# A change to a kernel

A Trainium2 kernel in raw Bass. Each change is traced through the code before it is run; then its result is given, and at the end why.

## The inputs

From the reference program:

~~~python
D_MODEL = 1024
BATCH = 1
SEQ = 128
DEPTH = 1
DEC_BATCH = 1
DEC_SEQ = 128
PAST_LEN = 128
GRID_W = 64
D_S5 = 768
S5_H = 16
N_S5_GROUPS = D_S5 // S5_H
S5_STATE = 64
D_FNET = D_MODEL - D_S5
N_FNET_GROUPS = 4
FNET_GW = D_FNET // N_FNET_GROUPS
N_EXPERTS = 32
TOP_K = 4
D_FF = D_MODEL
SWIGLU_LIMIT = 7.0
SWIGLU_ALPHA = 1.702
RMS_EPS = 1e-6
DT_MIN = 1e-3
DT_MAX = 1e-1
POS_TEMP = 10000.0
kernel_name = 'hymba_s5_fnet_moe_diffusion_step'
_drawn_inputs = setup_inputs
def setup_inputs(seed: int = 0) -> dict:
    key = jax.random.key(seed)
    ks = jax.random.split(key, 32)
    f32 = jnp.float32
    def nrm(k, shape, scale):
        return scale * jax.random.normal(k, shape, f32)
    G, P, H, E, D = N_S5_GROUPS, S5_STATE, S5_H, N_EXPERTS, D_MODEL
    lam_im = jnp.broadcast_to(jnp.pi * jnp.arange(P, dtype=f32), (DEPTH, 2, G, P)) + nrm(ks[7], (DEPTH, 2, G, P), 0.01)
    return {
        'x_prompt': nrm(ks[0], (BATCH, SEQ, D), 1.0),
        'x_sample': nrm(ks[1], (DEC_BATCH, DEC_SEQ, D), 1.0),
        'c': nrm(ks[2], (DEC_BATCH, D), 1.0),
        'state_s5_re': nrm(ks[3], (DEC_BATCH, DEPTH, 2, G, P), 0.3),
        'state_s5_im': nrm(ks[4], (DEC_BATCH, DEPTH, 2, G, P), 0.3),
        'c_ctx': nrm(ks[5], (D,), 1.0),
        'w_ada': nrm(ks[6], (DEPTH, D, 6 * D), D ** -0.5),
        'b_ada': nrm(ks[8], (DEPTH, 6 * D), 0.01),
        'norm1_g': 1.0 + nrm(ks[9], (DEPTH, D), 0.02),
        'w_in': nrm(ks[10], (DEPTH, D, D), D ** -0.5),
        's5_lam_re': -0.5 + nrm(ks[11], (DEPTH, 2, G, P), 0.01),
        's5_lam_im': lam_im,
        's5_log_dt': jax.random.uniform(ks[12], (DEPTH, 2, G), f32, math.log(DT_MIN), math.log(DT_MAX)),
        's5_b_re': nrm(ks[13], (DEPTH, 2, G, P, H), (2 * H) ** -0.5),
        's5_b_im': nrm(ks[14], (DEPTH, 2, G, P, H), (2 * H) ** -0.5),
        's5_c_re': nrm(ks[15], (DEPTH, 2, G, H, P), (2 * P) ** -0.5),
        's5_c_im': nrm(ks[16], (DEPTH, 2, G, H, P), (2 * P) ** -0.5),
        's5_d': nrm(ks[17], (DEPTH, D_S5), 1.0),
        's5_w_glu': nrm(ks[18], (DEPTH, D_S5, D_S5), D_S5 ** -0.5),
        'w_fnet': nrm(ks[19], (DEPTH, N_FNET_GROUPS, FNET_GW, FNET_GW), FNET_GW ** -0.5),
        'w_out': nrm(ks[20], (DEPTH, D, D), D ** -0.5),
        'norm2_g': 1.0 + nrm(ks[21], (DEPTH, D), 0.02),
        'w_router': nrm(ks[22], (DEPTH, D, E), D ** -0.5),
        'b_router': nrm(ks[23], (DEPTH, E), 0.01),
        'w_gate': nrm(ks[24], (DEPTH, E, D, D_FF), D ** -0.5),
        'b_gate': nrm(ks[25], (DEPTH, E, D_FF), 0.01),
        'w_up': nrm(ks[26], (DEPTH, E, D, D_FF), D ** -0.5),
        'b_up': nrm(ks[27], (DEPTH, E, D_FF), 0.01),
        'w_down': nrm(ks[28], (DEPTH, E, D_FF, D), D_FF ** -0.5),
        'b_down': nrm(ks[29], (DEPTH, E, D), 0.01),
        'norm_f_g': 1.0 + nrm(ks[30], (D,), 0.02),
    }
def setup_inputs(seed=0):
    import zlib
    import numpy as np
    out = dict(_drawn_inputs(seed))
    spreads = {}
    factors = {'s5_lam_re': 3.835,
     'b_router': 3.139,
     'b_gate': 8.0,
     'b_up': 8.0,
     'b_down': 8.0,
     'norm_f_g': 2.764}
    for name, (base, spread) in spreads.items():
        noise = np.random.default_rng([zlib.crc32(name.encode()), seed]).standard_normal(out[name].shape)
        drawn = base * np.exp(spread * noise) if base else spread * noise
        out[name] = __import__('jax').numpy.asarray(drawn.astype(out[name].dtype))
    for name, factor in factors.items():
        out[name] = (out[name] * factor).astype(out[name].dtype)
    return out
~~~

## The kernel

This version passes the check below. Parts that the changes do not touch are left out, as marked.

~~~python
import math
from contextlib import ExitStack
import numpy as np
import concourse.bass as bass
from concourse import mybir
F32 = mybir.dt.float32
BF16 = mybir.dt.bfloat16
I32 = mybir.dt.int32
ALU = mybir.AluOpType
ACT = mybir.ActivationFunctionType
AX = mybir.AxisListType
P = 128
D = 1024
L = 128
# ... lines 15 to 24 left out
NE = 32
SL_ = 32
NR = NE + 4 * 2 * L // SL_
NRT = NR + 1
HALF = 512
QU = D // 4
MODW = 256
EPS = 1e-6
# ... lines 33 to 39 left out
_C = {}
# ... lines 41 to 43 left out
    _C[_n] = (_w, _w + _k)
    _w += _k
CW = _w
# ... lines 47 to 60 left out
    tt = CH * (r % NC) + r // NC
# ... lines 62 to 69 left out
    put("eye", np.tile(np.eye(NE), (4, 1)))
# ... lines 71 to 120 left out
def build(nc, cst_d, pos_d, x_d, params_d, b_d, c_d, rows_d, skip_d, w_ada, w_in5, w_inf, w_glu, w_out, biases, w_router,
          b_router, w_gate, w_up, w_down, norm_f_g, y_prompt, y_sample, new_re, new_im):
    ctx = ExitStack()
    with ctx:
        BASE = 128 + SCRATCH
        SLOT = 4 * D * 4
        RING = BASE
# ... lines 128 to 133 left out
        X_OFF = RING + 11 * SLOT
# ... lines 135 to 141 left out
        HOME = (((9, 10), (5, 6), (3, 4)), ((7, 8), (1, 2), (11, 0)))
# ... lines 143 to 161 left out
        rb = at("rb", RING, [P, 3, D])
        h_mid = at("h_mid", RING + 12288, [P, D])
# ... lines 164 to 169 left out
        x_tok = at("x_tok", X_OFF, [P, 2, D])
# ... lines 171 to 184 left out
        CO = F_OFF + 8192 + 6144
        cst = at("cst", CO, [P, CW])
        CB = CO + _C["triu"][0] * 4
        otmp = at("otmp", CO + _C["ccbd"][0] * 4, [P, HALF])
        selT = at("selT", CB, [P, 2 * P])
        Xs = at("Xs", CB + 1024, [P, QU])
        XT = at("XT", CB + 2048, [P, 2, P])
        sel = at("sel", CB + 3072, [P, 2, SL_])
        selw = at("selw", CB + 3328, [P, 2, 4, SL_])
        selb = at("selb", CB + 4352, [96, SL_], BF16)
        MD = CO + CW * 4
# ... lines 196 to 201 left out
        ys = at("ys", MD + 4096, [P, QU])
# ... lines 203 to 207 left out
        GA = MD + 6 * MODW * 4
# ... lines 209 to 211 left out
        lg = at("lg", GA, [P, 2, NE])
        m8 = at("m8", GA + 256, [P, 2, 8])
        gt = at("gt", GA + 320, [P, 2, NE])
        eq = [at("eq0", GA + 576, [P, 2, NE])]
        ex = at("ex", GA + 1088, [P, 2, NE])
        rank = at("rank", GA + 1344, [P, 2, NE])
        comb = at("comb", GA + 1600, [P, 2, NE])
        r1c = at("r1c", GA + 1856, [P, 8])
        cnt = at("cnt", GA + 1888, [NE, 8])
        cmp = at("cmp", GA + 1920, [NE, 68])
        tbl = at("tbl", GA + 2208, [1, 168], I32)
        brt_f = at("brt_f", GA + 3008, [1, 68])
        full_rounds = at("full_rounds", GA + 3296, [NE, 8])
        rsm = at("rsm", GA + 3328, [P, 2, 2])
        cs = at("cs", GA + 3584, [P, 46])
        ss = at("ss", GA + 3584 + 192, [P, 8])
# ... lines 228 to 232 left out
        gfs = at("gfs", RING + HOME[0][0][0] * SLOT, [P, D])
        yo = at("yo", RING + SLOT, [P, 2, D])
        sq_end = at("sq_end", RING + SLOT + 8192, [P, 4, HALF])
        def C(name, rows=slice(None)):
            a, b = _C[name]
            return cst[rows, a:b]
        ps = ctx.enter_context(nc.psum_tensor("ps", [P, 8, HALF], F32))
        mods_dram = nc.dram_tensor("mod_rows_kept", [2, 3, D], F32, kind="Internal").ap()
        S = {}
        def sem(name):
            if name not in S:
                S[name] = ctx.enter_context(nc.semaphore(name))
            return S[name]
        N_T = 10
        NB = 5
# ... lines 248 to 251 left out
        first, bank_of, turn_of, uses = {}, [], [], [0] * 8
        for n_, k_ in STAGES:
            first[n_] = len(bank_of)
            for i_ in range(k_ if isinstance(k_, int) else len(k_)):
                b_ = len(bank_of) % NB if isinstance(k_, int) else k_[i_]
# ... lines 257 to 260 left out
        bank_drained = [sem(f"bank_drained{b}") for b in range(8)]
        def bank(stage, i=0):
            return ps[:, bank_of[first[stage] + i], :]
        def claim(pe, stage, i=0):
            n = first[stage] + i
            if turn_of[n]:
                pe.wait_ge(bank_drained[bank_of[n]], turn_of[n])
            return bank(stage, i)
# ... lines 269 to 271 left out
        def drained(ins, stage, i=0):
            ins.then_inc(bank_drained[bank_of[first[stage] + i]], 1)
        def emptied(eng, stage, i=0):
            n = first[stage] + i
            eng.wait_ge(bank_drained[bank_of[n]], turn_of[n] + 1)
        OUT = [[ps[:, dq, tau * QU:(tau + 1) * QU] for dq in range(4)] for tau in range(2)]
        def out_half(h):
            return ps[:, 2 * h:2 * h + 2, :].rearrange("p q (t c) -> p q t c", t=2)
        pG, pU, pX, pY = (ps[:, b, 0:QU] for b in (4, 5, 6, 7))
        pA, pS, pT = (ps[:, b, QU:2 * QU] for b in (4, 5, 6))
# ... lines 282 to 303 left out
        def store_tokens(eng, j):
            for s, t in ((0, y_prompt), (1, y_sample)):
                rows, tau = tok_rows(j, s)
                eng.dma_start(t[0].rearrange("(c j) d -> j c d", j=CH)[j], yo[rows, tau, :]).then_inc(sem("y_out"), 16)
        W3 = (w_gate, w_up, w_down)
        UNITS = ("gate", "up", "down", "down_end")
        LAST = NE // 2 - 1
        last_in = [sem(f"last_expert_row{k}_in") for k in range(4)]
        unit_in = [[sem(f"{turn}_expert_{u}_in") for u in UNITS] for turn in ("even", "odd")]
# ... lines 313 to 330 left out
        def _(sp):
            def load(dst, src, s):
                sp.dma_start(dst, src).then_inc(sem(s), 16)
            def early(unit):
                h, turn = early_home[unit], early_turn[unit]
                if turn:
                    sp.wait_ge(early_used[h], turn)
# ... lines 338 to 388 left out
            def load_matrix(w, turn, m):
                a, b = HOME[turn][m]
                sp.dma_start(pairs[a][:, :, :].rearrange("p k c -> p (k c)"), whole(w)).then_inc(unit_in[turn][m], 16)
            def load_half(w, turn, b):
                sp.dma_start(ring[HOME[turn][2][b]][:, :, :].rearrange("p k c -> p (k c)"), half(w, b))\
                    .then_inc(unit_in[turn][2 + b], 16)
# ... lines 395 to 401 left out
            for b in range(4):
                load(rb[32 * b:32 * b + 32, :, :].rearrange("p n d -> p (n d)"),
                     mods_dram[b % 2:b % 2 + 1, 0:3, :].rearrange("s j d -> s (j d)").broadcast_to([32, 3 * D]), "rb_in")
# ... lines 405 to 407 left out
            sp.wait_ge(bank_full, first["zT"] + 3)
            prefetch(0, 1)
            sp.wait_ge(sem("yc_ready"), 3)
            prefetch(0, 2)
            prefetch(1, 0)
# ... lines 413 to 422 stand in the diff
            sp.wait_ge(sem("tables"), 1)
            with sp.Fori(1, LAST) as pair:
                for turn in range(2):
                    e = 2 * pair + turn
                    done = rounds_before(e - 1)
                    for m in range(2):
                        sp.wait_ge(unit_used[m], done)
                        load_matrix(W3[m][0, bass.ds(e, 1)].rearrange("e f c -> (e f) c"), turn, m)
                    down = w_down[0, bass.ds(e, 1)].rearrange("e f c -> (e f) c")
                    if turn == 0:
                        sp.wait_ge(unit_used[3], done)
                        load_matrix(down, turn, 2)
# ... lines 435 to 457 left out
            sp.wait_ge(sem("y_ready"), 1)
# ... lines 459 to 480 left out
        def _(pool):
# ... lines 482 to 487 left out
            for g2 in range(2):
                r0 = 64 * g2 + 32
                pool.tensor_tensor(KK[r0:r0 + 16, 0, :, :], KK[r0:r0 + 16, 0, :, :], skip[r0:r0 + 16, :, :], ALU.add)\
# ... lines 491 to 498 left out
            pool.tensor_tensor(mod[:, 4 * MODW:5 * MODW], mod[:, 4 * MODW:5 * MODW], gains[:, 1, :], ALU.mult)\
                .then_inc(sem("gs2_ready"), 1)
            pool.wait_ge(sem("mT_ready"), 1)
            for s in range(2):
                pool.tensor_tensor(wrs[:, :, s, :], wrt[:, :, :], modT2[:, 1, :, s].unsqueeze(2).broadcast_to([P, KD, NE]),
# ... lines 504 to 515 stand in the diff
                    pool.tensor_tensor(by_k, natural(h_mid[:, h]), natural(rb[:, 1, h]), ALU.add)\
                        .then_inc(sem("h2_ready"), 1)
        @block.tensor
        def _(pe):
            ident = C("ident")
            def tr(out, src):
                k = src.shape[0]
                return pe.transpose(out, src, ident[0:k, 0:k])
            def full(ins):
                ins.then_inc(bank_full, 1)
            def mod_half(j, b_):
                out = mod_bank(j)
                w = early_wait(pe, (j, b_))
                for k in range(4):
                    kk = 4 * b_ + k
                    for q in range(4):
                        ins = pe.matmul(out[32 * q:32 * q + 32, :], cs[:, 2 * kk:2 * kk + 32],
                                        w[:, k, q * MODW:(q + 1) * MODW], start=(kk == 0), stop=(kk == 7 and j < 2),
                                        skip_group_check=True)
                ins.then_inc(early_used[early_home[j, b_]], 1)
                if b_ == 0:
                    return
                if j < 2:
                    pe.wait_ge(early_used[early_home[j, b_]], early_turn[j, b_] + 1)
# ... lines 540 to 608 left out
            pe.wait_ge(bank_drained[6], 1)
# ... lines 610 to 696 left out
            turn_rows(ps[:, 7, 256:512], 4).then_inc(sem("mT_full"), 1)
# ... lines 698 to 707 left out
            pe.matmul(ps[0:2, 6, 0:NE], C("ones", slice(0, 1))[:, 0:2], brt[:, :], start=False, stop=True,
                      skip_group_check=True).then_inc(sem("lgr_full"), 1)
# ... lines 710 to 758 left out
            pe.wait_ge(sem("x2_ready"), 2)
            for i in range(2):
                turn_x2(claim(pe, "xT0", i), 0, i)
            o3 = claim(pe, "o3")
# ... lines 763 to 765 left out
            b = claim(pe, "lg0")
            logits(b, 0, 0)
            full(logits(b, 0, 1))
            project_out(o3, 1, 1, range(2, 6), None, None)
            pe.wait_ge(sem("x2_ready"), 3)
            turn_x2(claim(pe, "xT1"), 1, 0)
            full(project_out(o3, 1, 1, range(6, 8), None, KD - 1))
# ... lines 773 to 787 stand in the diff
                    for dq in range(4):
                        ins = pe.matmul(pX[32 * dq:32 * dq + 32, :], sel[:, tau, :],
                                        h2[:, tau, dq * QU:(dq + 1) * QU], start=(tau == 0), stop=(tau == 1),
                                        skip_group_check=True)
                ins.then_inc(sem("gathered"), 1)
            def turn_x(r):
                pe.wait_ge(sem("Xs_ready"), r + 1)
# ... lines 795 to 808 stand in the diff
            pe.wait_ge(sem("h2_ready"), 4)
            gather(0)
            pe.wait_ge(sem("cmp_ready"), 1)
            b = claim(pe, "tb")
            pe.matmul(b[0:1, 0:NRT], C("ones", slice(0, NE))[:, 0:1], cmp[:, 0:NRT], start=True, stop=True)
            pe.matmul(b[0:1, NRT:2 * NRT], cnt[:, 1:2], cmp[:, 0:NRT], start=True, stop=True)
            pe.matmul(b[0:1, 2 * NRT + NE:2 * NRT + NE + 1], cnt[:, 1:2], C("ones", slice(0, NE))[:, 0:1], start=True, stop=True)
# ... lines 816 to 823 stand in the diff
                for tau in range(2):
                    for dq in range(4):
                        rows = slice(32 * dq, 32 * dq + 32)
# ... lines 827 to 833 stand in the diff
                    if m == 1:
                        pe.wait_ge(sem("selT_ready"), 2 * R + 2)
                    for fq in range(4):
                        pe.matmul(out[32 * fq:32 * fq + 32, :], selb[:, :], bias3[:, m, fq * QU:(fq + 1) * QU],
                                  start=True, stop=False, skip_group_check=True)
                    for k in range(KD):
                        if k == 0:
                            pe.wait_ge(unit_in[turn][m], 16 * pair + 16)
                        for fq in range(4):
                            ins = pe.matmul(out[32 * fq:32 * fq + 32, :], XT[:, k % 2, (k // 2) * 32:(k // 2) * 32 + 32],
                                            tile_of(turn, m, k)[:, fq * QU:(fq + 1) * QU], start=False,
# ... lines 845 to 850 stand in the diff
                    ins = pe.matmul(pY[32 * dq:32 * dq + 32, :], selb[:, :], bias3[:, 2, dq * QU:(dq + 1) * QU],
                                    start=True, stop=False, skip_group_check=True)
                ins.then_inc(sem("selb_free"), 1)
                pe.wait_ge(sem("act_ready"), R + 1)
                for n in range(2):
                    ins = tr(pA[:, n * P:(n + 1) * P], acts[:, n::2])
                ins.then_inc(sem("act_turned"), 1)
                turn_x(R + 1)
                pe.wait_ge(sem("selw_ready"), R + 1)
                for tau in range(2):
                    ins = tr(pS[:, tau * P:(tau + 1) * P], selw[:, tau, :, :].rearrange("p a b -> p (a b)"))
                ins.then_inc(sem("sel_turned"), 1)
                pe.wait_ge(sem("actT_ready"), R + 1)
                for k in range(KD):
                    if last and k > 3:
                        pe.wait_ge(last_in[k - 4], 16)
                    elif k == 0 or k == 4 and apart(turn, 2):
                        pe.wait_ge(unit_in[turn][2 + k // 4], 16 * pair + 16)
                    for dq in range(4):
                        ins = pe.matmul(pY[32 * dq:32 * dq + 32, :], actT[:, k % 2, (k // 2) * 32:(k // 2) * 32 + 32],
                                        tile_of(turn, 2, k)[:, dq * QU:(dq + 1) * QU], start=False, stop=(k == KD - 1),
                                        skip_group_check=True)
                    if k % 4 == 3:
                        ins.then_inc(unit_used[2 + k // 4], 1)
            for bb_ in range(8):
                if uses[bb_]:
# ... lines 877 to 883 stand in the diff
                        expert_round(R, pair, turn)
            with pe.Fori(round_start(NE - 2), round_start(NE - 1)) as R:
# ... lines 886 to 892 stand in the diff
                drained(act.copy(dst, src), stage, i)
                emptied(act, stage, i)
                act.sem_inc(sem(s), 1)
            act.wait_ge(sem("params_in"), 16)
            act.activation(sc[:, 1, :], PT[:, 192:240], ACT.Exp).then_inc(sem("dt_ready"), 1)
            act.wait_ge(sem("er_ready"), 1)
# ... lines 899 to 903 left out
            act.copy(P4[0:64, :, :, :], Ap[0:64, :, 3::-1, :]).then_inc(sem("P4_ready"), 1)
            act.copy(P4[64:128, :, :, :], Ap[64:128, :, 0:4, :]).then_inc(sem("P4_ready"), 1)
            copy_signal(cst[:, _C["ccbd"][0]:_C["ccbd"][0] + 512], filled(act, "m12"), "m12", 0, "m12_ready")
            act.copy(Aj[0:64, :, :, :], Ap[0:64, :, 1:5, :]).then_inc(sem("tables_laid"), 1)
            act.copy(Aj[64:128, :, :, :], Ap[64:128, :, 4:0:-1, :]).then_inc(sem("tables_laid"), 1)
# ... lines 909 to 912 left out
            act.copy(a4(0, 0), per_stream(Ap[:, 0, 4, :])).then_inc(sem("tables_laid"), 1)
            act.copy(a4(0, 1), per_stream(Ap[:, 0, 4, :])).then_inc(sem("tables_laid"), 1)
            act.copy(a4(1, 0), per_stream(Ap[:, 1, 4, :])).then_inc(sem("tables_laid"), 1)
            act.mul(a4(1, 1), per_stream(Ap[:, 1, 4, :]), -1.0).then_inc(sem("tables_laid"), 1)
            act.wait_ge(sem("pos_added"), 1)
            for tau in range(2):
                act.activation(h_tok[:, tau, :], x_tok[:, tau, :], ACT.Square, scale=D ** -0.5, accum_out=ss[:, tau:tau + 1])\
                    .then_inc(sem("ss_ready"), 1)
            act.wait_ge(sem("ss_ready"), 2)
            act.activation(ss[:, 4:6], ss[:, 0:2], ACT.Sqrt, bias=EPS).then_inc(sem("rms_ready"), 1)
            act.wait_ge(sem("rs_ready"), 1)
            for tau in range(2):
                act.mul(h_tok[:, tau, :], x_tok[:, tau, :], ss[:, 6 + tau:7 + tau]).then_inc(sem("h_ready"), 1)
            def gt_out(r, stage, i, at):
                b = filled(act, stage, i)
                drained(act.copy(GT[:, r, 4 * at:4 * at + 4, :], b.rearrange("p (k x) -> p k x", x=P)), stage, i)
# ... lines 929 to 934 left out
            for k in (0, 1, 4, 5):
                b = filled(act, "hT", k // 2)[:, (k % 2) * 256:(k % 2 + 1) * 256]
                for s in range(2):
                    act.activation(one_stream(hT[:, k, :], s), one_stream(b, s), ACT.Identity, scale=modT1[:, 0, k, s:s + 1],
                                   bias=modT1[:, 1, k, s:s + 1]).then_inc(sem("hT_act"), 1)
                if k % 2 == 1:
                    act.wait_ge(sem("hT_act"), 4 * (k // 4 + 1))
                    act.sem_inc(bank_drained[bank_of[first["hT"] + k // 2]], 1)
            def uc_halves(n):
                for tau in range(2):
                    b = filled(act, f"u{n}", tau)
                    uc_out(act.copy, b, tau, n, 0).then_inc(sem("uc_ready"), 1)
                    drained(uc_out(act.copy, b, tau, n, 1), f"u{n}", tau)
# ... lines 948 to 957 left out
            act.copy(bb[fwd, :, :, 0, :], gm[fwd, :, :, 3, :]).then_inc(sem("bb_laid"), 1)
            act.copy(bb[bwd, :, :, 1, :], gm[bwd, :, :, 0, :]).then_inc(sem("bb_laid"), 1)
            act.copy(bb[fwd, 0, :, 2, :], gm[fwd, 0, :, 3, :]).then_inc(sem("bb_laid"), 1)
            act.copy(bb[bwd, 0, :, 2, :], gm[bwd, 0, :, 0, :]).then_inc(sem("bb_laid"), 1)
            act.mul(bb[fwd, 1, :, 2, :], gm[fwd, 1, :, 3, :], -1.0).then_inc(sem("bb_laid"), 1)
            act.mul(bb[bwd, 1, :, 2, :], gm[bwd, 1, :, 0, :], -1.0).then_inc(sem("bb_laid"), 1)
# ... lines 964 to 969 left out
            for i in range(12):
                loc_out(act.copy, filled(act, "loc", i), i, 0).then_inc(sem("loc_ready_act"), 1)
# ... lines 972 to 983 left out
            def lay_states(t, halves=(0, 1)):
                act.wait_ge(sem("state"), t + 3)
                for d in halves:
                    state_rows(act.copy, t, d).then_inc(sem("states_laid"), 1)
# ... lines 988 to 1023 left out
            for kb in range(3):
                b = filled(act, "zT", kb)
                drained(zt_out(act.copy, b, kb), "zT", kb)
                emptied(act, "zT", kb)
                act.sem_inc(sem("zT_ready"), 1)
            act.copy(lgr[:, NE:NE + 2], C("eye", slice(0, 2))[:, 0:2]).then_inc(sem("lgr_ready"), 1)
            act.wait_ge(sem("lgr_full"), 1)
            act.copy(lgr[:, 0:NE], ps[0:2, 6, 0:NE]).then_inc(sem("lgr_ready"), 1)
            for i in range(3):
                if i == 2:
                    act.wait_ge(sem("lgc_full"), 1)
                    act.copy(lgc[:, :], ps[:, 6, 256:256 + NE + 2]).then_inc(sem("lgc_ready"), 1)
# ... lines 1036 to 1042 left out
            act.copy(gate2[0][:, :], b[:, 0:QU]).then_inc(sem("gate2_ready"), 1)
            drained(act.copy(gate2[1][:, :], b[:, QU:2 * QU]), "g2")
            emptied(act, "g2")
            act.sem_inc(sem("gate2_ready"), 1)
            act.activation(ss[:, 2:3], ss[:, 4:5], ACT.Sqrt)
# ... lines 1048 to 1051 left out
                                  fso[NP * g2:NP * g2 + NP, r, :].rearrange("k (d p) -> k d p", d=2))\
                        .then_inc(sem("state_out"), 16)
            def norm2(tau):
                act.wait_ge(sem("x2_ready"), 2 * tau + 2)
                act.activation(h2[:, tau, :], x_tok[:, tau, :], ACT.Square, scale=D ** -0.5, accum_out=ss[:, tau:tau + 1])\
                    .then_inc(sem("ss_ready"), 1)
# ... lines 1058 to 1066 stand in the diff
                b = filled(act, stage, n)
                copy_signal(hT[:, 4 * i:4 * i + 4, tau * P:(tau + 1) * P], b.rearrange("p (k x) -> p k x", x=P),
# ... lines 1069 to 1080 stand in the diff
                act.wait_ge(sem("gcl_ready"), R + 1)
                act.activation(sgm[:, :], gcl[:, :], ACT.Sigmoid, scale=1.702).then_inc(sem("sgm_ready"), 1)
                empty_x(R + 1)
                act.wait_ge(sem("sel_turned"), R + 1)
                for st in range(2):
                    act.activation(one_stream(selT[:, :], st), one_stream(pS, st), ACT.Identity,
# ... lines 1087 to 1104 stand in the diff
            act.wait_ge(sem("state_out"), 64)
        @block.vector
        def _(dve):
            n_ = [0]
            def link(ins):
                n_[0] += 1
                ins.then_inc(sem("dve_chain"), 1)
                dve.wait_ge(sem("dve_chain"), n_[0])
            def tt(o, a, b_, op):
                link(dve.tensor_tensor(o, a, b_, op))
# ... lines 1115 to 1186 left out
            dve.wait_ge(sem("rms_ready"), 1)
            link(dve.reciprocal(ss[:, 6:8], ss[:, 4:6]))
            dve.sem_inc(sem("rs_ready"), 1)
# ... lines 1190 to 1199 left out
            dve.sem_inc(bank_drained[bank_of[first["m1T"]]], 1)
            for k in (2, 3, 6, 7):
                b = filled(dve, "hT", k // 2)[:, (k % 2) * 256:(k % 2 + 1) * 256]
                for s in range(2):
                    dve.tensor_scalar(one_stream(hT[:, k, :], s), one_stream(b, s), modT1[:, 0, k, s:s + 1],
                                      modT1[:, 1, k, s:s + 1], ALU.mult, ALU.add).then_inc(sem("hT_dve"), 1)
                if k % 2 == 1:
                    dve.wait_ge(sem("hT_dve"), 4 * (k // 4 + 1))
                    dve.sem_inc(bank_drained[bank_of[first["hT"] + k // 2]], 1)
# ... lines 1209 to 1233 left out
            for i in range(12):
                link(loc_out(dve.tensor_copy, filled(dve, "loc", i), i, 1))
                dve.wait_ge(sem("loc_ready_act"), i + 1)
                dve.sem_inc(bank_drained[bank_of[first["loc"] + i]], 1)
            def both(step):
                return SL[:, step, :, :]
            for step in range(NC):
# ... lines 1241 to 1243 left out
                dve.tensor_tensor(both(step + 1), both(step + 1), scan_p[:, :, :], ALU.add).then_inc(sem("state"), 1)
# ... lines 1245 to 1261 left out
            def residual(tau, dh, stage, i=0):
                h = slice(dh * HALF, (dh + 1) * HALF)
                b = filled(dve, stage, i)
                tt(otmp[:, :], b, rb[:, 0, h], ALU.mult)
                dve.sem_inc(bank_drained[bank_of[first[stage] + i]], 1)
                tt(x_tok[:, tau, h], x_tok[:, tau, h], otmp[:, :], ALU.add)
                dve.sem_inc(sem("x2_ready"), 1)
            def scales(tau):
                dve.wait_ge(sem("rms_ready"), 2 + tau)
                link(dve.reciprocal(ss[:, 6 + tau:7 + tau], ss[:, 4 + tau:5 + tau]))
                dve.sem_inc(sem("rs_ready"), 1)
                tt(rsm[:, tau, :], lgc[:, NE:NE + 2], ss[:, 6 + tau:7 + tau].broadcast_to([P, 2]), ALU.mult)
            def logits(tau):
                b = filled(dve, f"lg{tau}")
                link(dve.scalar_tensor_tensor(out=lg[:, tau, :], in0=b[:, 0:NE], scalar=rsm[:, tau, 0:1], in1=lgc[:, 0:NE],
                                              op0=ALU.mult, op1=ALU.add))
# ... lines 1278 to 1283 stand in the diff
            scales(0)
# ... lines 1285 to 1290 stand in the diff
            dve.sem_inc(bank_drained[bank_of[first["xT2"]]], 1)
# ... lines 1292 to 1311 stand in the diff
                                   ALU.mult, ALU.is_lt))
            link(dve.tensor_reduce(cnt[:, 1:2], full_rounds[:, :], AX.X, ALU.add))
            dve.sem_inc(sem("rounds_ready"), 1)
            link(dve.scalar_tensor_tensor(out=rank[:, :, :], in0=b[:, 0:2 * NE].rearrange("p (t e) -> p t e", e=NE),
                                          scalar=1.0, in1=gt[:, :, :], op0=ALU.add, op1=ALU.mult))
            dve.sem_inc(bank_drained[bank_of[first["rk"]]], 1)
            link(dve.tensor_scalar(rank[:, :, :], rank[:, :, :], -1.0, None, ALU.add))
# ... lines 1319 to 1345 stand in the diff
                e = dve.value_load(tbl[0:1, bass.ds(r, 1)], min_val=0, max_val=NE - 1)
                base = dve.value_load(tbl[0:1, bass.ds(r + NRT, 1)], min_val=0, max_val=256 - SL_)
                return e, cst[:, bass.ds(base + lo, SL_)]
            def select(r):
                e, slots = expert_of(r)
                for tau in range(2):
                    ins = dve.tensor_scalar(sel[:, tau, :], slots, rank[:, tau, bass.ds(e, 1)], None, ALU.is_equal)
                ins.then_inc(sem("sel_ready"), 1)
                return e
            def select_weighted(r):
                e, slots = expert_of(r)
                for tau in range(2):
                    ins = dve.tensor_scalar(selw[:, tau, :, :], slots.unsqueeze(1).broadcast_to([P, 4, SL_]),
# ... lines 1359 to 1362 left out
            with dve.Fori(0, total) as R:
                dve.wait_ge(sem("gathered"), R + 1)
                e1 = select(R + 1)
                select_weighted(R)
                dve.wait_ge(unit_used[0], R + 1)
                dve.tensor_scalar(gcl[:, :], pG, 7.0, None, ALU.min).then_inc(sem("gcl_ready"), 1)
                dve.wait_ge(unit_used[1], R + 1)
                dve.tensor_scalar(upc[:, :], pU, 7.0, -7.0, ALU.min, ALU.max).then_inc(sem("upc_ready"), 1)
                dve.wait_ge(sem("upc_ready"), R + 1)
                dve.wait_ge(sem("gcl_ready"), R + 1)
                dve.scalar_tensor_tensor(out=upc[:, :], in0=upc[:, :], scalar=1.0, in1=gcl[:, :], op0=ALU.add,
                                         op1=ALU.mult).then_inc(sem("glin_ready"), 1)
                dve.wait_ge(sem("glin_ready"), R + 1)
                dve.wait_ge(sem("sgm_ready"), R + 1)
                dve.tensor_tensor(acts[:, :], upc[:, :], sgm[:, :], ALU.mult).then_inc(sem("act_ready"), 1)
                dve.wait_ge(sem("selb_free"), R + 1)
                bias_row(e1)
                dve.wait_ge(sem("act_turned"), R + 1)
                dve.tensor_copy(actT[:, :, :], pA.rearrange("p (n x) -> p n x", x=P)).then_inc(sem("actT_ready"), 1)
                dve.wait_ge(sem("X_turned"), R + 2)
                dve.tensor_copy(XT[:, :, :], pT.rearrange("p (n x) -> p n x", x=P)).then_inc(sem("XT_ready"), 1)
                dve.wait_ge(sem("selT_ready"), 2 * R + 4)
                dve.tensor_scalar(slot_s[:, :], slot_w[:, :], 0.0, None, ALU.is_gt).then_inc(sem("slot_s_ready"), 1)
                dve.wait_ge(sem("slot_s_ready"), R + 1)
                dve.tensor_scalar(g2x[:, :], gate2[0][:, :], slot_s[:, 0:1], None, ALU.mult).then_inc(sem("g2x_ready"), 1)
                dve.wait_ge(sem("g2x_ready"), 2 * R + 1)
                dve.scalar_tensor_tensor(out=g2x[:, :], in0=gate2[1][:, :], scalar=slot_s[:, 1:2], in1=g2x[:, :],
                                         op0=ALU.mult, op1=ALU.add).then_inc(sem("g2x_ready"), 1)
                dve.wait_ge(sem("g2x_ready"), 2 * R + 2)
                dve.wait_ge(unit_used[3], R + 1)
# ... lines 1393 to 1414 stand in the diff
    from concourse.bass_utils import run_bass_kernel_spmd
    nc = bacc.Bacc("TRN2", target_bir_lowering=False, num_devices=1, dynamic_dma_scratch_size=SCRATCH)
    arrays, args = {}, []
    for name, a in laid_out({k: np.asarray(v) for k, v in inputs.items()}):
        a = np.ascontiguousarray(a)
        arrays[f"in_{name}"] = a
# ... lines 1421 to 1426 left out
~~~

## The check

Each version is built for the chip and then run in the instruction-level simulator with its race detector on. The run must end, and the outputs must be finite and agree with the reference within bounds. A version can fail by a data race, a semaphore race, a deadlock, NaN or inf, wrong values, a read of memory that it has not written, or a refusal by the build. The simulator fills memory that was never written with NaN and refuses most reads of bytes that still belong to an earlier tile.

## Change 1, to the kernel above

~~~diff
--- before.py
+++ after.py
@@ -413,10 +413,11 @@
             sp.wait_ge(bank_full, first["o3"] + 1)
             prefetch(1, 1)
             sp.wait_ge(sem("x2_ready"), 4)
-            sp.wait_ge(sem("x2_seeded"), 1)
+            sp.wait_ge(sem("x2_seeded"), 4)
+            sp.wait_ge(sem("hg_ready"), 3)
             sp.wait_ge(bank_full, first["lg1"] + 1)
+            load_half(w_down[0, 1], 1, 0)
             sp.wait_ge(sem("h2_ready"), 4)
-            load_half(w_down[0, 1], 1, 0)
             load_half(w_down[0, 1], 1, 1)
             def rounds_before(e):
                 return sp.value_load(tbl[0:1, bass.ds(e + 2 * NRT, 1)], min_val=1, max_val=NR)
@@ -504,12 +505,17 @@
                                    ALU.mult).then_inc(sem("wrs_ready"), 1)
             pool.wait_ge(sem("rb_in"), 16 * 4)
             for tau in range(2):
-                pool.wait_ge(sem("x2_ready"), 2 * tau + 2)
                 if tau:
                     pool.wait_ge(sem("h2_ready"), 2)
-                pool.tensor_tensor(h_mid[:, :], x_tok[:, tau, :], rb[:, 2, :], ALU.mult).then_inc(sem("hg_ready"), 1)
-                pool.wait_ge(sem("hr_ready"), tau + 1)
+                    for b_ in range(2):
+                        h = slice(b_ * HALF, (b_ + 1) * HALF)
+                        pool.wait_ge(sem("x2_ready"), 3 + b_)
+                        pool.tensor_tensor(h_mid[:, h], x_tok[:, tau, h], rb[:, 2, h], ALU.mult).then_inc(sem("hg_ready"), 1)
+                else:
+                    pool.wait_ge(sem("x2_ready"), 2)
+                    pool.tensor_tensor(h_mid[:, :], x_tok[:, tau, :], rb[:, 2, :], ALU.mult).then_inc(sem("hg_ready"), 1)
                 for b_ in range(2):
+                    pool.wait_ge(sem("hr_ready"), 2 if tau == 0 else 3 + b_)
                     h = slice(b_ * HALF, (b_ + 1) * HALF)
                     natural = lambda a: a.rearrange("p (r kk k) -> p r kk k", kk=4, k=2)
                     by_k = h2[:, tau, :].rearrange("p (kk r k) -> p r kk k", kk=4, k=2)[:, 64 * b_:64 * b_ + 64]
@@ -773,15 +779,15 @@
             pe.wait_ge(sem("xT_ready"), 3)
             b = claim(pe, "lg1")
             logits(b, 1, 0)
+            pe.wait_ge(sem("mask_ready"), 1)
+            rk = claim(pe, "rk")
+            pe.matmul(rk[:, 0:NE], C("triu"), gt[:, 0, :], start=True, stop=True, skip_group_check=True)
+            pe.matmul(rk[:, NE:2 * NE], C("ones"), gt[:, 0, :], start=False, stop=False, skip_group_check=True)
+            pe.matmul(rk[0:NE, 64:65], gt[:, 0, :], C("ones")[:, 0:1], start=False, stop=False, skip_group_check=True)
             pe.wait_ge(sem("x2_ready"), 4)
             turn_x2(claim(pe, "xT2"), 1, 1)
             pe.wait_ge(sem("xT_ready"), 4)
             full(logits(b, 1, 1))
-            for dq in range(4):
-                pe.wait_ge(bank_drained[dq], uses[dq])
-                ins = pe.matmul(ps[:, dq, :], ident, x_tok[:, :, dq * QU:(dq + 1) * QU], start=True, stop=False,
-                                skip_group_check=True)
-            ins.then_inc(sem("x2_seeded"), 1)
             def gather(r):
                 pe.wait_ge(sem("sel_ready"), r + 1)
                 for tau in range(2):
@@ -795,14 +801,9 @@
                 for n in range(2):
                     ins = tr(pT[:, n * P:(n + 1) * P], Xs[:, n::2])
                 ins.then_inc(sem("X_turned"), 1)
-            pe.wait_ge(sem("mask_ready"), 1)
-            b = claim(pe, "rk")
-            for tau in range(2):
-                ins = pe.matmul(b[0:NE, 64:65], gt[:, tau, :], C("ones")[:, 0:1], start=(tau == 0), stop=(tau == 1))
-            pe.matmul(b[:, 0:NE], C("triu"), gt[:, 0, :], start=True, stop=True)
-            pe.matmul(b[:, NE:2 * NE], C("ones"), gt[:, 0, :], start=True, stop=False)
-            ins = pe.matmul(b[:, NE:2 * NE], C("triu"), gt[:, 1, :], start=False, stop=True)
-            full(ins)
+            pe.wait_ge(sem("mask_ready"), 2)
+            pe.matmul(rk[0:NE, 64:65], gt[:, 1, :], C("ones")[:, 0:1], start=False, stop=True, skip_group_check=True)
+            full(pe.matmul(rk[:, NE:2 * NE], C("triu"), gt[:, 1, :], start=False, stop=True, skip_group_check=True))
             pe.wait_ge(sem("rounds_ready"), 1)
             b = claim(pe, "cu")
             full(pe.matmul(b[0:NE, 0:1], C("triu", slice(0, NE))[:, 0:NE], cnt[:, 1:2], start=True, stop=True))
@@ -816,8 +817,6 @@
             full(pe.matmul(b[0:1, 2 * NRT:2 * NRT + NE], cnt[:, 1:2], C("triu", slice(0, NE))[:, 0:NE],
                            start=True, stop=True))
             turn_x(0)
-            pe.wait_ge(sem("tables"), 1)
-            total = pe.value_load(tbl[0:1, 2 * NRT + NE:2 * NRT + NE + 1], min_val=NE, max_val=NR)
             def scatter(r):
                 pe.wait_ge(sem("ys_ready"), r + 2)
                 pe.wait_ge(sem("selT_ready"), 2 * r + 4)
@@ -827,7 +826,7 @@
                         ins = pe.matmul(OUT[tau][dq], selT[rows, tau * P:(tau + 1) * P], ys[rows, :],
                                         start=False, stop=False, skip_group_check=True)
                 ins.then_inc(sem("scattered"), 1)
-            def expert_round(R, pair, turn, last=False):
+            def expert_round(R, pair, turn, last=False, bound=None):
                 pe.wait_ge(sem("XT_ready"), R + 1)
                 pe.wait_ge(sem("selb_ready"), R + 1)
                 for m, out in ((0, pG), (1, pU)):
@@ -845,6 +844,9 @@
                                             stop=(k == KD - 1), skip_group_check=True)
                     ins.then_inc(unit_used[m], 1)
                     if m == 0:
+                        if bound is not None:
+                            pe.wait_ge(sem("tables"), 1)
+                            pe.reg_load(bound, tbl[0:1, 2 * NRT + 1:2 * NRT + 2])
                         gather(R + 1)
                 scatter(R - 1)
                 for dq in range(4):
@@ -877,7 +879,13 @@
                     pe.wait_ge(bank_drained[bb_], uses[bb_])
             def round_start(e):
                 return pe.value_load(tbl[0:1, bass.ds(e + 2 * NRT, 1)], min_val=0, max_val=NR)
-            with pe.Fori(0, LAST) as pair:
+            pe.wait_ge(sem("x2_seeded"), 4)
+            with pe.register("rounds_of_first") as bound:
+                with pe.Fori(0, bound) as R:
+                    expert_round(R, 0, 0, bound=bound)
+            with pe.Fori(round_start(1), round_start(2)) as R:
+                expert_round(R, 0, 1)
+            with pe.Fori(1, LAST) as pair:
                 for turn in range(2):
                     e = 2 * pair + turn
                     with pe.Fori(round_start(e), round_start(e + 1)) as R:
@@ -886,7 +894,7 @@
                 expert_round(R, LAST, 0)
             with pe.Fori(round_start(NE - 1), round_start(NE)) as R:
                 expert_round(R, LAST, 1, last=True)
-            scatter(total - 1)
+            scatter(pe.value_load(tbl[0:1, 2 * NRT + NE:2 * NRT + NE + 1], min_val=NE, max_val=NR) - 1)
         @block.scalar
         def _(act):
             def copy_signal(dst, src, stage, i, s):
@@ -1058,9 +1066,11 @@
                 act.wait_ge(sem("ss_ready"), 3 + tau)
                 act.activation(ss[:, 4 + tau:5 + tau], ss[:, tau:tau + 1], ACT.Sqrt, bias=EPS).then_inc(sem("rms_ready"), 1)
             def scale_row(tau):
-                act.wait_ge(sem("hg_ready"), tau + 1)
                 act.wait_ge(sem("rs_ready"), tau + 2)
-                act.mul(h_mid[:, :], h_mid[:, :], ss[:, 6 + tau:7 + tau]).then_inc(sem("hr_ready"), 1)
+                for b_ in range(2):
+                    h = slice(b_ * HALF, (b_ + 1) * HALF)
+                    act.wait_ge(sem("hg_ready"), 1 if tau == 0 else 2 + b_)
+                    act.mul(h_mid[:, h], h_mid[:, h], ss[:, 6 + tau:7 + tau]).then_inc(sem("hr_ready"), 1)
             norm2(0)
             scale_row(0)
             for tau, i, stage, n in ((0, 0, "xT0", 0), (0, 1, "xT0", 1), (1, 0, "xT1", 0)):
@@ -1069,12 +1079,18 @@
                             stage, n, "xT_ready")
             norm2(1)
             scale_row(1)
+            for dq in range(4):
+                act.wait_ge(bank_drained[dq], uses[dq])
+                act.copy(ps[:, dq, :].rearrange("p (t c) -> p t c", t=2), x_tok[:, :, dq * QU:(dq + 1) * QU])\
+                    .then_inc(sem("x2_seeded"), 1)
             act.wait_ge(sem("lmax_ready"), 1)
             act.activation(ex[:, :, :], eq[0][:, :, :], ACT.Exp).then_inc(sem("ex_ready"), 1)
             def empty_x(r):
                 act.wait_ge(sem("gathered"), r + 1)
                 act.copy(Xs[:, :], pX).then_inc(sem("Xs_ready"), 1)
             empty_x(0)
+            act.wait_ge(sem("X_turned"), 1)
+            act.copy(XT[:, :, :], pT.rearrange("p (n x) -> p n x", x=P)).then_inc(sem("XT_ready"), 1)
             act.wait_ge(sem("tables"), 1)
             total = act.value_load(tbl[0:1, 2 * NRT + NE:2 * NRT + NE + 1], min_val=NE, max_val=NR)
             with act.Fori(0, total) as R:
@@ -1087,18 +1103,15 @@
                                    accum_out=slot_w[:, st:st + 1]).then_inc(sem("selT_ready"), 1)
             act.activation(ss[:, 2:3], ss[:, 6:7], ACT.Sqrt)
             act.wait_ge(sem("scattered"), total + 1)
-            for h in range(2):
-                if h:
-                    act.wait_ge(sem("xg_ready"), 1)
-                for tau in range(2):
-                    act.activation(sq_end[:, 2 * h + tau, :].rearrange("p (q c) -> p q c", q=2), out_half(h)[:, :, tau, :], ACT.Square,
-                                   scale=D ** -0.5, accum_out=rsm[:, h, tau:tau + 1]).then_inc(sem("ss_ready"), 1)
-            act.wait_ge(sem("ms_ready"), 1)
-            act.activation(ss[:, 4:6], ss[:, 0:2], ACT.Sqrt, bias=EPS).then_inc(sem("rms_ready"), 1)
-            act.wait_ge(sem("rs_ready"), 4)
-            act.wait_ge(sem("xg_ready"), 2)
-            act.mul(yo[:, 1, :], yo[:, 1, :], ss[:, 7:8]).then_inc(sem("y1_ready"), 1)
-            act.wait_ge(sem("y1_ready"), 1)
+            for tau in range(2):
+                for h in range(2):
+                    if h or tau:
+                        act.wait_ge(sem("xg_ready"), 2 * tau + h)
+                    act.activation(sq_end[:, 2 * tau + h, :].rearrange("p (q c) -> p q c", q=2), out_half(h)[:, :, tau, :], ACT.Square,
+                                   scale=D ** -0.5, accum_out=rsm[:, tau, h:h + 1]).then_inc(sem("ss_ready"), 1)
+                act.wait_ge(sem("ms_ready"), tau + 1)
+                act.activation(ss[:, 4 + tau:5 + tau], ss[:, tau:tau + 1], ACT.Sqrt, bias=EPS).then_inc(sem("rms_ready"), 1)
+            act.wait_ge(sem("y_ready"), 2)
             for j in (2, 3):
                 store_tokens(act, j)
             act.wait_ge(sem("y_out"), 16 * 8)
@@ -1278,6 +1291,13 @@
                 link(dve.scalar_tensor_tensor(out=lg[:, tau, :], in0=b[:, NE:2 * NE], scalar=rsm[:, tau, 1:2],
                                               in1=lg[:, tau, :], op0=ALU.mult, op1=ALU.add))
                 dve.sem_inc(bank_drained[bank_of[first[f"lg{tau}"]]], 1)
+            def choose(tau):
+                link(dve.max(m8[:, tau, :], lg[:, tau, :]))
+                link(dve.tensor_scalar(eq[0][:, tau, :], lg[:, tau, :], m8[:, tau, 0:1], None, ALU.subtract))
+                link(dve.memset(m8[:, tau, 4:8], 3.0e38))
+                link(dve.match_replace(rank[:, tau, :], m8[:, tau, :], lg[:, tau, :], -3.0e38))
+                tt(gt[:, tau, :], lg[:, tau, :], rank[:, tau, :], ALU.is_gt)
+                dve.sem_inc(sem("mask_ready"), 1)
             residual(0, 0, "o", 0)
             residual(0, 1, "o", 1)
             dve.wait_ge(sem("lgc_ready"), 1)
@@ -1285,6 +1305,7 @@
             residual(1, 0, "o", 2)
             dve.wait_ge(sem("state_out"), 64)
             logits(0)
+            choose(0)
             residual(1, 1, "o3")
             b = filled(dve, "xT2")
             link(dve.tensor_copy(hT[:, 4:8, P:2 * P], b.rearrange("p (k x) -> p k x", x=P)))
@@ -1292,20 +1313,13 @@
             dve.sem_inc(sem("xT_ready"), 1)
             scales(1)
             logits(1)
-            for tau in range(2):
-                link(dve.max(m8[:, tau, :], lg[:, tau, :]))
+            choose(1)
+            dve.sem_inc(sem("lmax_ready"), 1)
             wide = lambda a: a.broadcast_to([P, 2, NE])
-            tt(eq[0][:, :, :], lg[:, :, :], wide(m8[:, :, 0:1]), ALU.subtract)
-            dve.sem_inc(sem("lmax_ready"), 1)
-            link(dve.memset(m8[:, :, 4:8], 3.0e38))
-            for tau in range(2):
-                link(dve.match_replace(rank[:, tau, :], m8[:, tau, :], lg[:, tau, :], -3.0e38))
-            tt(gt[:, :, :], lg[:, :, :], rank[:, :, :], ALU.is_gt)
-            dve.sem_inc(sem("mask_ready"), 1)
-            dve.wait_ge(sem("ex_ready"), 1)
-            tt(ex[:, :, :], ex[:, :, :], gt[:, :, :], ALU.mult)
-            link(dve.tensor_reduce(r1c[:, 4:6], ex[:, :, :], AX.X, ALU.add))
-            link(dve.reciprocal(r1c[:, 6:8], r1c[:, 4:6]))
+            def bias_row(e):
+                dve.tensor_copy(selb[:, :], cst[0:96, bass.ds(e + _C["eye"][0], 1)].broadcast_to([96, SL_]))\
+                    .then_inc(sem("selb_ready"), 1)
+            bias_row(0)
             b = filled(dve, "rk")
             link(dve.tensor_scalar(cnt[:, 0:1], b[0:NE, 64:65], 1.0, None, ALU.max))
             link(dve.tensor_scalar(full_rounds[:, :], C("iota", slice(0, NE))[:, 0:8], float(SL_), cnt[:, 0:1],
@@ -1319,27 +1333,25 @@
             for tau in range(2):
                 ins = dve.tensor_scalar(sel[:, tau, :], C("iota")[:, 0:SL_], rank[:, tau, 0:1], None, ALU.is_equal)
             ins.then_inc(sem("sel_ready"), 1)
-            tt(comb[:, :, :], ex[:, :, :], wide(r1c[:, 6:8].unsqueeze(2)), ALU.mult)
             b = filled(dve, "cu")
             tt(cnt[:, 4:5], b[0:NE, 0:1], cnt[:, 1:2], ALU.add)
             dve.sem_inc(bank_drained[bank_of[first["cu"]]], 1)
             link(dve.tensor_scalar(cmp[:, 0:NRT], C("iota", slice(0, NE))[:, 0:NRT], cnt[:, 4:5], None, ALU.is_ge))
             dve.sem_inc(sem("cmp_ready"), 1)
-            def bias_row(e):
-                dve.tensor_copy(selb[:, :], cst[0:96, bass.ds(e + _C["eye"][0], 1)].broadcast_to([96, SL_]))\
-                    .then_inc(sem("selb_ready"), 1)
-            bias_row(0)
+            dve.wait_ge(sem("ex_ready"), 1)
+            tt(ex[:, :, :], ex[:, :, :], gt[:, :, :], ALU.mult)
+            link(dve.tensor_reduce(r1c[:, 4:6], ex[:, :, :], AX.X, ALU.add))
+            link(dve.reciprocal(r1c[:, 6:8], r1c[:, 4:6]))
+            tt(comb[:, :, :], ex[:, :, :], wide(r1c[:, 6:8].unsqueeze(2)), ALU.mult)
             dve.memset(ys[:, :], 0.0).then_inc(sem("ys_ready"), 1)
+            dve.memset(selT[:, :], 0.0).then_inc(sem("selT_ready"), 2)
             b = filled(dve, "tb")
+            link(dve.tensor_copy(tbl[:, 2 * NRT:2 * NRT + 1 + NE], b[0:1, 2 * NRT:2 * NRT + 1 + NE]))
             link(dve.tensor_scalar(tbl[:, 0:NRT], b[0:1, 0:NRT], float(NE - 1), None, ALU.min))
             tt(brt_f[:, 0:NRT], C("iota", slice(0, 1))[:, 0:NRT], b[0:1, NRT:2 * NRT], ALU.subtract)
             link(dve.tensor_scalar(tbl[:, NRT:2 * NRT], brt_f[:, 0:NRT], float(SL_), None, ALU.mult))
-            link(dve.tensor_copy(tbl[:, 2 * NRT:2 * NRT + 1 + NE], b[0:1, 2 * NRT:2 * NRT + 1 + NE]))
             dve.sem_inc(bank_drained[bank_of[first["tb"]]], 1)
             dve.sem_inc(sem("tables"), 1)
-            dve.memset(selT[:, :], 0.0).then_inc(sem("selT_ready"), 2)
-            dve.wait_ge(sem("X_turned"), 1)
-            dve.tensor_copy(XT[:, :, :], pT.rearrange("p (n x) -> p n x", x=P)).then_inc(sem("XT_ready"), 1)
             total = dve.value_load(tbl[0:1, 2 * NRT + NE:2 * NRT + NE + 1], min_val=NE, max_val=NR)
             lo = _C["iota"][0]
             def expert_of(r):
@@ -1393,22 +1405,30 @@
                 dve.tensor_tensor(ys[:, :], pY, g2x[:, :], ALU.mult).then_inc(sem("ys_ready"), 1)
             dve.wait_ge(sem("scattered"), total + 1)
             dve.wait_ge(sem("gainf_in"), 16)
-            for h in (1, 0):
-                if h == 0:
-                    dve.wait_ge(sem("ss_ready"), 6)
+            def with_gain(tau, h):
                 cols = slice(h * HALF, (h + 1) * HALF)
-                dve.tensor_tensor(yo[:, :, cols].rearrange("p t (q c) -> p q t c", q=2), out_half(h),
-                                  gfs[:, cols].rearrange("p (q c) -> p q c", q=2).unsqueeze(2).broadcast_to([P, 2, 2, QU]),
-                                  ALU.mult).then_inc(sem("xg_ready"), 1)
-            dve.wait_ge(sem("ss_ready"), 8)
-            tt(ss[:, 0:2], rsm[:, 0, :], rsm[:, 1, :], ALU.add)
-            dve.sem_inc(sem("ms_ready"), 1)
-            dve.wait_ge(sem("rms_ready"), 4)
-            link(dve.reciprocal(ss[:, 6:8], ss[:, 4:6]))
-            dve.sem_inc(sem("rs_ready"), 1)
-            dve.wait_ge(sem("xg_ready"), 2)
-            link(dve.tensor_scalar(yo[:, 0, :], yo[:, 0, :], ss[:, 6:7], None, ALU.mult))
-            dve.sem_inc(sem("y_ready"), 1)
+                dve.tensor_tensor(yo[:, tau, cols].rearrange("p (q c) -> p q c", q=2), out_half(h)[:, :, tau, :],
+                                  gfs[:, cols].rearrange("p (q c) -> p q c", q=2), ALU.mult).then_inc(sem("xg_ready"), 1)
+            def mean_square(tau):
+                dve.wait_ge(sem("ss_ready"), 6 + 2 * tau)
+                tt(ss[:, tau:tau + 1], rsm[:, tau, 0:1], rsm[:, tau, 1:2], ALU.add)
+                dve.sem_inc(sem("ms_ready"), 1)
+            def finish(tau):
+                dve.wait_ge(sem("rms_ready"), 4 + tau)
+                link(dve.reciprocal(ss[:, 6 + tau:7 + tau], ss[:, 4 + tau:5 + tau]))
+                dve.wait_ge(sem("xg_ready"), 2 * tau + 2)
+                link(dve.tensor_scalar(yo[:, tau, :], yo[:, tau, :], ss[:, 6 + tau:7 + tau], None, ALU.mult))
+                dve.sem_inc(sem("y_ready"), 1)
+            with_gain(0, 1)
+            dve.wait_ge(sem("ss_ready"), 5)
+            with_gain(0, 0)
+            mean_square(0)
+            with_gain(1, 1)
+            finish(0)
+            dve.wait_ge(sem("ss_ready"), 7)
+            with_gain(1, 0)
+            mean_square(1)
+            finish(1)
 _OUTS = [(1, L, D), (1, L, D), (1, 1, 2, G, ST), (1, 1, 2, G, ST)]
 def kernel(**inputs):
     import concourse.bacc as bacc
~~~

### Trace

1. The hunks, in the diff's order.
- SP: `x2_seeded` threshold 1 to 4, new wait `hg_ready` 3, first `load_half` (ring 11) moved before `h2_ready` 4.
- Pool: tau 1 gain product on `h_mid` split in halves; `hr_ready` thresholds 2, 3, 4.
- PE: first half of `rk` moved before `xT2`; identity seeding of banks 0 to 3 removed; rest of `rk` after `mask_ready` 2; total load moved to the end; expert 0 loops on register `bound`, loaded inside the loop; wait `x2_seeded` 4.
- ACT: `scale_row` in halves; `act.copy` seeds banks 0 to 3; first `XT` copy; final norm per stream.
- DVE: `choose(tau)`; `bias_row(0)`, softmax sums, `selT` memset and table writes reordered; tail per stream.

2. SP. `HOME[1][2]` is (11, 0), and `X_OFF = RING + 11 * SLOT`, so the early load covers `x_tok` (8 KiB of the 16 KiB slot). Does every reader finish first? `x2_seeded` 4 covers the ACT copies, and `norm2(1)` precedes them with its own `ss_ready` wait. `hg_ready` 3 covers the Pool products, and `bank_full` of `lg1` covers the PE transposes. The second load covers `rb` (12288 bytes) and `h_mid` (4096), exactly one slot, and still waits for `h2_ready` 4. What lies in the upper 8 KiB of slot 11 is left out. The printed accesses are ordered.

3. Pool and ACT halves. Tau 0: `hg_ready` goes to 1 and ACT increments `hr_ready` to 1 and 2; Pool waits for 2. Tau 1: Pool waits for `h2_ready` 2, then `x2_ready` 3 and 4, raising `hg_ready` to 2 and 3. ACT waits for 2 and 3 on the matching halves and raises `hr_ready` to 3 and 4; Pool waits for `3 + b_`. The halves agree.

4. `rk` written bits. The first matmul has `start=True` over all four quadrants and clears the bank; columns 32 to 63 and column 64 then overwrite on clear bits. After `mask_ready` 2, gt of tau 1 adds on set bits. Columns 0 to 31 are final after the first matmul. The claim moved ahead of `xT2`; `STAGES` is left out, so its bank turn cannot be settled here. `mask_ready` 1 comes from `choose(0)`, which needs only `lg0` and earlier work, so that wait itself closes.

5. Seeding. The removed identity matmuls had `start=True` over 512 columns and set every bit. `act.copy` into `ps[:, dq, :]` follows `bank_drained[dq]` at `uses[dq]`, and PE waits for `x2_seeded` 4 before any scatter, so ordering is present. But `scatter` uses `start=False`. The Trainium skill's PSUM page says ScalarE writes do not set the bits, so a later matmul overwrites the seed where the bit is clear. Do the former users leave all 512 bits set? Logit stages use columns 0 to 63, and any transposes that each clear the bank would leave 128. The flags in `turn_x2` and the bank list are left out, so this is a strong suspicion of lost residual, not a settled one. Step 9 looks elsewhere for a settled fault.

6. Register loop. `Fori(0, bound)` opens before `reg_load`. The value is `tbl[2*NRT+1]`, the start of expert 1, at least 1 because `cnt` is floored at 1. A loop that tests at its end would see it loaded; the builder's test position is not printed. On trip R=0 the load waits for `tables` 1, and later trips reload the same value. `round_start(1)` follows that wait.

7. `choose`. Each tau runs max, subtract, memset of columns 4 to 7, match_replace and is_gt, all linked. `m8[:, tau, 0:1]` is read before the memset and does not overlap it. `lmax_ready` follows both taus, so ACT's `Exp` sees all of `eq0`. `mask_ready` reaches 1 and 2 as PE expects.

8. `XT` by ACT. It waits for `X_turned` 1; DVE supplies later increments at `R + 1`, giving count 1 for round 0 and 2 after DVE's copy in R=0. DVE's write there waits for `X_turned` 2, whose PE transposes follow PE's XT reads of round 0. The new owner is ordered.

9. `selT` memset. The overlay is printed: `CB = CO + _C["triu"][0] * 4` and `selT = at("selT", CB, [P, 2 * P])`. So `selT` occupies CB to CB+1023 on all partitions, and `C("triu")`, starting at the same byte and read 128 columns wide as stationary operand, occupies CB to CB+511. The memset therefore destroys `triu`. Before the change it stood after `b = filled(dve, "tb")`, which waited for the last PE read of `triu`. Now it stands before that wait.

10. Is there still a PE read of `triu` then? The `tb` group ends with `full(pe.matmul(b[0:1, 2 * NRT:2 * NRT + NE], cnt[:, 1:2], C("triu", slice(0, NE))[:, 0:NE], ...))`. It reads partitions 0 to 31, columns 0 to 31, bytes CB to CB+127. PE starts that group only after `h2_ready` 4, `gather(0)` and `cmp_ready` 1. DVE raises `cmp_ready`, waits for `ex_ready`, runs four linked operations, memsets `ys`, then memsets `selT`.

11. Could another wait order the two? `filled(dve, "cu")` covers PE only through the earlier `cu` matmul, the previous `triu` read. `ex_ready` comes from ACT's `Exp`, which follows `lmax_ready` and the seeding copies, none of which waits for `tb`. The `dve_chain` waits cover DVE alone. PE's `tb` read never waits for `selT_ready`, so neither direction is ordered. If the memset wins, the round starts become zero sums as well.

12. Neighbouring moves. `bias_row(0)` writes CB+4352 to CB+4415, past `triu`; the constant there is left out. ACT's `Xs` begins at CB+1024, clear of `triu`. Table writes all follow `filled(dve, "tb")`, and `comb` is made before the loop.

13. Tail. Stream 0: `ss_ready` 5, 6, then `ms_ready` 1 and `rms_ready` 4; stream 1: 7, 8, then 2 and 5. `xg_ready` 1 to 3 and `ss_ready` 5 to 7 alternate PSUM access between DVE and ACT on banks 2-3 and 0-1. ACT's step for tau 1, h 0 waits for `xg_ready` 2 while DVE may be in `with_gain(1, 1)` on banks 2-3; the banks differ. `y_ready` 2 covers the store.

14. Weighing. The `selT` memset against PE's `tb` read of `triu` is unordered on every schedule and sits before the expert rounds, so it is met first. The lost PSUM seed would show only in the outputs, as wrong values, and depends partly on unseen lines. The forecast is a data race on the SBUF bytes at CB.

Verdict before the run: it fails with a data race (chance of passing: 4 in 100).

### Result

The version failed with a data race.

~~~text
RaceCondition: Single-core race (core 0)
WRITE(selT_109) without proper synchronization with prior op READ(cst_107) which is PE instruction #851, but this WRITE is only synchronized with PE instructions through #842.
Prior Instruction I-1399 :  PE Matmult wait:S[bank_drained4]>=12 out=[dt.float32@ps_set+2048:[[4096, 1], [1, 65]]] in=[dt.float32@cmp_139_set:[[68, 32], [1, 65]], dt.float32@cst_107_set+544:[[1568, 32], [1, 1]]] start_tensor_calc=True stop_tensor_calc=True tile_size=(32, 32) tile_position=(0, 0) 
Current Instruction I-3545 : DVE Memset out=[dt.float32@selT_109_set:[[256, 128], [1, 256]]] mode=Const constant=0  update:S[selT_ready]+=2
~~~

## Trying a fix

Steps 9 to 11 found this fault. I-3545 is the early `selT` memset. The reported I-1399, PE #851, is `tb`'s first matmul reading `ones` at `cst_107_set+544`, rather than step 10's `triu`; DVE knows PE through #842. The memset needs `filled(dve, "tb")` before it.

~~~diff
--- before.py
+++ after.py
@@ -1345,6 +1345,6 @@
             tt(comb[:, :, :], ex[:, :, :], wide(r1c[:, 6:8].unsqueeze(2)), ALU.mult)
             dve.memset(ys[:, :], 0.0).then_inc(sem("ys_ready"), 1)
+            b = filled(dve, "tb")
             dve.memset(selT[:, :], 0.0).then_inc(sem("selT_ready"), 2)
-            b = filled(dve, "tb")
             link(dve.tensor_copy(tbl[:, 2 * NRT:2 * NRT + 1 + NE], b[0:1, 2 * NRT:2 * NRT + 1 + NE]))
             link(dve.tensor_scalar(tbl[:, 0:NRT], b[0:1, 0:NRT], float(NE - 1), None, ALU.min))
~~~

`filled(dve, "tb")` waits for the group's last matmul, so the memset follows every read of `ones` and `triu` there. Counts and space stay the same, and no PE instruction up to that matmul waits for `selT_ready`. Two risks remain from the change: the PSUM seed that ACT writes may meet clear written bits, giving wrong values, and `bound` is loaded only inside its own loop. They weigh about as much as the cure. Chance of passing: 56 in 100.

The patched version passed the check.

The run confirms that the race goes once the memset follows the last `tb` matmul; it was not run on a chip. The patch cures the fault, and that matmul itself reads `triu`, so the order is no more than needed. It gives up clearing `selT` while `tb` is computed; the table writes follow the clear on DVE's queue, as they already did in change 1. The memset's old place, after `tables`, would also do. The check did not object to the forecast's two risks.

## Why change 1 failed

The rule that decides the case is the message's: a write needs an ordering with the earlier read of the same bytes. DVE raises `cmp_ready`, which releases the `tb` matmuls, and in the failing version it waited for none of them before clearing. Before the change `filled(dve, "tb")` protected these constants.

A chip could be harmed: the Trainium skill's architecture overview calls unsynchronized access by independent engines a real hazard. Zeroed `ones` or `triu` columns would give wrong round tables (not run).

The trace in hindsight. Steps 9 to 11 decided it, and these three hold. Steps 1 and 13 wrongly call `tau` a stream: `rb` holds row `b % 2` of the two streams on each group of 32 partitions and serves both values of `tau`, so `tau` is a token tile that holds both streams. The waits that step 13 counts are unaffected. Step 9's 1024 bytes also reach `ones`, whose read in the same group the trace did not follow; it lacks the same order.

Step 5's doubt about the seed rests on left-out flags and banks. The patched version keeps those `act.copy` lines and passed, so the check did not object; the chip remains open. Step 4's claim turn and step 6's loop test rested on left-out lines or builder behaviour, and the patched version keeps both.

To carry over. When a memset or copy into a buffer laid over constants is moved earlier on its queue, list every constant within the buffer's full byte span. Then check that the last read of each, on every engine that reads it, is still ordered before the write.
